# A change to a kernel

A Trainium2 kernel in raw Bass. Each change is traced through the code before it is run; then its result is given, and at the end why.

## The inputs

From the reference program:

~~~python
D_MODEL = 1024
BATCH = 1
SEQ = 128
DEPTH = 2
DEC_BATCH = 1
DEC_SEQ = 512
PAST_LEN = 128
GRID_W = 64
EPS = 1e-6
ROPE_BASE = 10000.0
Q_BLOCK = 128
N_BRANCH = 4
BRANCH_W = D_MODEL // 4
NA_HEADS = 4
NA_HEAD_DIM = 64
NA_KH = 8
NA_KW = 16
MLA_HEADS = 4
MLA_NOPE = 64
MLA_ROPE = 32
MLA_V = 64
MLA_Q_RANK = 384
MLA_KV_RANK = 256
DF_HEADS = 4
DF_HD = 32
DF_V = 64
SSM_HEADS = 4
SSM_P = 64
SSM_GROUPS = 2
SSM_N = 64
SSM_CONV = 3
SSM_CHUNK = 128
SSM_CONV_DIM = SSM_HEADS * SSM_P + 2 * SSM_GROUPS * SSM_N
N_EXPERTS = 16
EXPERT_FF = 1024
CAP_FACTOR = 2
IN_WIDTHS = (NA_HEADS * NA_HEAD_DIM, NA_HEADS * NA_HEAD_DIM, NA_HEADS * NA_HEAD_DIM,
             MLA_Q_RANK, MLA_KV_RANK, MLA_ROPE,
             DF_HEADS * 2 * DF_HD, DF_HEADS * 2 * DF_HD, DF_HEADS * DF_V,
             SSM_HEADS * SSM_P, SSM_HEADS * SSM_P, SSM_GROUPS * SSM_N, SSM_GROUPS * SSM_N, 2 * SSM_HEADS,
             N_BRANCH * D_MODEL)
IN_WIDTH = sum(IN_WIDTHS)
~~~

The reference program's inputs, by name, type and shape:

~~~text
x_prompt: float32 [1, 128, 1024]
x_sample: float32 [1, 512, 1024]
cache_na_k: float32 [1, 2, 128, 4, 64]
cache_na_v: float32 [1, 2, 128, 4, 64]
cache_mla_ckv: float32 [1, 2, 128, 256]
cache_mla_krope: float32 [1, 2, 128, 32]
cache_df_k: float32 [1, 2, 128, 4, 2, 32]
cache_df_v: float32 [1, 2, 128, 4, 64]
state_ssm: float32 [1, 2, 2, 4, 64, 64]
c: float32 [1, 1024]
c_ctx: float32 [1024]
mod_w: float32 [2, 1024, 6144]
mod_b: float32 [2, 6144]
norm1_g: float32 [2, 1024]
norm2_g: float32 [2, 1024]
w_in: float32 [2, 1024, 7080]
na_rel_bias: float32 [2, 4, 15, 31]
mla_q_norm_g: float32 [2, 384]
mla_kv_norm_g: float32 [2, 256]
mla_w_uq: float32 [2, 384, 384]
mla_w_ukv: float32 [2, 256, 512]
df_lambda: float32 [2, 4, 32]
df_subln_g: float32 [2, 64]
ssm_conv_w: float32 [2, 3, 512]
ssm_conv_b: float32 [2, 512]
ssm_dt_bias: float32 [2, 2, 4]
ssm_a_log: float32 [2, 2, 4]
ssm_d: float32 [2, 4]
ssm_norm_g: float32 [2, 256]
w_branch: float32 [2, 4, 256, 1024]
w_out: float32 [2, 1024, 1024]
router_w: float32 [2, 1024, 16]
exp_w_gate: float32 [2, 16, 1024, 1024]
exp_w_up: float32 [2, 16, 1024, 1024]
exp_w_down: float32 [2, 16, 1024, 1024]
final_norm_g: float32 [1024]
~~~

## The kernel

This version passes the check below. Parts that the changes do not touch are left out, as marked.

~~~python
import math
from contextlib import ExitStack, contextmanager
import numpy as np
import concourse.bass as bass
from concourse import mybir
F32 = mybir.dt.float32
F32R = mybir.dt.float32r
ALU = mybir.AluOpType
ACT = mybir.ActivationFunctionType
AXX = mybir.AxisListType.X
P = 128
D = 1024
KD = D // P
SAMPLE, PROMPT, CTX = 512, 128, 128
T = SAMPLE + PROMPT
NT = T // P
KEYS = SAMPLE + CTX + PROMPT
OWN_P = SAMPLE + CTX
DEPTH = 2
GRID_W = 64
ROWS = SAMPLE // GRID_W
EPS = 1e-6
HEADS = 4
# ... lines 24 to 26 left out
SLOTS = CAP_S + CAP_P
QR, KVR, ROPE = 384, 256, 32
# ... lines 29 to 35 left out
class Count:
    def __init__(self, sem):
        self.sem, self.n = sem, 0
    def mark(self, ins):
        self.n += 1
        ins.then_inc(self.sem, 1)
        return self.n
    def link(self, eng, ins):
        self.mark(ins)
        eng.wait_ge(self.sem, self.n)
class Load:
    def __init__(self, sem):
        self.sem, self.n = sem, 0
# ... lines 49 to 58 left out
        def sem(name):
            s = own.enter_context(nc.semaphore(name))
            sems.append(s.num)
            return s
        def sb(name, shape, dt=F32):
            return own.enter_context(nc.sbuf_tensor(name, shape, dt))
        block = ExitStack()
# ... lines 66 to 69 left out
def layer_row(ap, layer):
    names = " ".join(f"d{i}" for i in range(len(ap.shape) - 1))
    first, rest = ("d0", names.split(" ", 1)[1] if " " in names else "")
    return ap[bass.ds(layer, 1)].rearrange(f"l {names} -> (l {first}) {rest}".strip())
def chunk_columns(vec):
    return vec.rearrange("(c p) -> p c", p=P)
C_ID, C_LE, C_GE, C_ROT, C_BLK, C_ONE, C_SLOT, C_WIN = 0, 128, 256, 384, 512, 640, 768, 768 + SLOTS
# ... lines 77 to 81 left out
V_MODB, V_N1, V_N2, V_QG, V_KVG, V_SUB, V_CW, V_CB, V_DTB, V_ALOG, V_SD, V_SG, V_LAM = (
# ... lines 83 to 89 left out
K_NA, K_DF, K_CKV, K_KR, K_N = 0, 2, 4, 6, 7
# ... lines 91 to 99 left out
        g["ps"] = whole.enter_context(nc.psum_tensor("ps", [P, 8, 512], F32))
        g["cst"] = sb("cst", [P, C_END])
        g["x"] = sb("x", [P, KD, T])
        g["h"] = sb("h", [P, KD, T])
        g["vec"] = sb("vec", [P, V_END])
# ... lines 105 to 129 left out
                    tensor(attn, "kt", [P, K_N, KEYS])
                    tensor(attn, "qt", [P, 4, T])
                    tensor(attn, "v", [P, 6, 512])
                    tensor(attn, "cq", [P, 3, T])
# ... lines 134 to 160 left out
IN_RAW, EXPERT_RAW = [P, 2, KD, 2 * P + 4], [P, 4, KD, 512]
FEATURE_UNITS = FEATURE_CHUNKS // 2
def in_unit(i):
    return (i * 2 * P, 2 * P) if i < FEATURE_UNITS else (M_V + (i - FEATURE_UNITS) * IN_RAW[3], IN_RAW[3])
def load_in(sp, io, g, layer, i):
    c, n = in_unit(i)
    sp.dma_start(g["in_raw"][:, i % 2, :, 0:n], layer_row(io["w_mix"], layer).rearrange("(k p) n -> p k n", p=P)[:, :, c:c + n]).then_inc(
# ... lines 168 to 175 left out
def begin(nc, io, g):
    cond, silu, vec = g["cond"], g["silu"], g["vec"]
    with stage(nc) as (block, sem, sb):
# ... lines 179 to 185 left out
        def _(sp):
            sp.dma_start(cond[:], io["cond"]).then_inc(cond_loaded, 16)
            rest.start(sp, g["cst"][:], io["cst"])
            for i in range(MOD_A):
                part.load(sp, i)
            sp.dma_start(vec[:], layer_row(io["vec"], 0)).then_inc(vec_loaded, 16)
            rest.start(sp, g["x"][:], io["x"])
            rest.start(sp, g["fin"][:], io["fin"])
            sp.wait_ge(rest.sem, rest.total)
        @block.scalar
        def _(act):
            act.wait_ge(cond_loaded, 16)
            act.activation(th[:], cond[:], ACT.Tanh, scale=0.5).then_inc(tanh_done, 1)
        @block.tensor
        def _(pe):
            pe.wait_ge(chain.sem, 3)
            for i in range(MOD_A):
                part.products(pe, i)
            pe.wait_ge(rest.sem, 48)
            for i in range(MOD_A):
                part.columns(pe, i)
        @block.vector
        def _(v):
            chain.mark(v.memset(silu[:], 0.0))
            v.wait_ge(tanh_done, 1)
            chain.link(v, v.scalar_tensor_tensor(out=th2[:], in0=th[:], scalar=1.0, in1=cond[:], op0=ALU.add, op1=ALU.mult))
            chain.mark(v.tensor_scalar(silu[:, :, 0:2], th2[:], 0.5, None, ALU.mult))
            for i in range(MOD_A):
                part.copy(v, i)
            v.wait_ge(vec_loaded, 16)
            part.add_bias(v)
            part.gain(v, g["gs1"][:], 8, V_N1)
class Modulation:
    def __init__(self, io, g, layer, name, sem, sb, first, n, width, slots, bank, banks, held=0):
        self.io, self.g, self.layer, self.first, self.n, self.width = io, g, layer, first, n, width
        self.bank, self.banks, self.blocks = bank, banks, width // P
# ... lines 222 to 225 left out
        self.sums_done, self.rows_done, self.cols_done, self.added = (
            sem(name + "_mod_" + k) for k in ("sums_done", "rows_done", "cols_done", "added"))
    def sums(self, i):
        return self.g["ps"][:, self.bank + i % self.banks, 0:P]
    def columns_place(self):
        return self.g["ps"][:, self.bank, 256:256 + 2 * self.blocks * self.n]
    def load(self, sp, i):
        n = len(self.slots)
        if i >= n:
            sp.wait_ge(self.sums_done, i - n + 1)
        src = self.io["mod_w"][bass.ds(self.layer, 1)] if not isinstance(self.layer, int) else self.io["mod_w"][self.layer:self.layer + 1]
        c = self.first * P + i * self.width
        sp.dma_start(self.slots[i % n], src.rearrange("l (k p) n -> p (l k) n", p=P)[:, :, c:c + self.width]).then_inc(
            self.raw_loaded[i % n], 16)
    def products(self, pe, i):
# ... lines 241 to 250 left out
        last.then_inc(self.sums_done, 1)
    def copy(self, v, i):
        v.wait_ge(self.sums_done, i + 1)
# ... lines 254 to 256 left out
    def columns(self, pe, i):
        pe.wait_ge(self.rows_done, i + 1)
        picked = self.g["cst"][:, C_ID:C_ID + P].rearrange("p (q r) -> p q r", q=4)[:, :, 0:2]
# ... lines 260 to 265 left out
    def add_bias(self, v):
        a, z = self.first, self.first + self.blocks * self.n
        v.wait_ge(self.cols_done, self.n)
        v.tensor_tensor(self.g["mod"][:, a:z, :], self.columns_place().rearrange("p (a b) -> p a b", b=2),
                        self.g["vec"][:, V_MODB + a:V_MODB + z].unsqueeze(2).broadcast_to([P, z - a, 2]), ALU.add).then_inc(self.added, 1)
        v.wait_ge(self.added, 1)
    def gain(self, v, out, first, norm_gain):
        v.scalar_tensor_tensor(out=out, in0=self.g["mod"][:, first:first + KD, :], scalar=1.0,
                               in1=self.g["vec"][:, norm_gain:norm_gain + KD].unsqueeze(2).broadcast_to([P, KD, 2]),
# ... lines 275 to 278 left out
QW = T // 4
def norm(nc, g, name, gain, shift, fetch=None, store=None, keep=None, ahead=None):
    ps, x, h, cst = g["ps"], g["x"], g["h"], g["cst"]
    with stage(nc) as (block, sem, sb):
        ms = sb(name + "_ms", [P, QW])
        root = sb(name + "_root", [P, QW])
        rstd = sb(name + "_rstd", [P, QW])
        xn = sb(name + "_xn", [P, 4, T])
        sq_ready, sums_done, ms_ready, root_ready, rstd_ready, spread_done, xn_ready, h_ready = (
            sem(name + s) for s in ("_sq_ready", "_sums_done", "_ms_ready", "_root_ready", "_rstd_ready", "_spread_done", "_xn_ready", "_h_ready"))
        vsq_ready = sem(name + "_vector_sq_ready")
        def quarters(a):
            return a.rearrange("p (q t) -> p q t", q=4)
        sums, spread = ps[:, 4, 0:QW], ps[:, 4:8, 0:QW]
# ... lines 293 to 300 left out
        def _(sp):
            if fetch:
                fetch(sp)
            if ahead:
                for i in range(2, MOD_A):
                    part.load(sp, i)
                sp.dma_start(g["vec"][:], layer_row(io["vec"], next_layer)).then_inc(vec_loaded, 16)
            if keep is not None:
                sp.dma_start(keep, x[:]).then_inc(kept, 16)
                sp.wait_ge(kept, 16)
            if store is not None:
                for k in range(KD):
                    sp.wait_ge(h_ready, k + 1)
                    sp.dma_start(store[:, k], h[:, k]).then_inc(stored, 16)
                sp.wait_ge(stored, 16 * KD)
        @block.scalar
        def _(act):
            for k in range(0, KD, 2):
                act.activation(h[:, k], x[:, k], ACT.Square).then_inc(sq_ready, 1)
            act.wait_ge(ms_ready, 1)
            act.activation(root[:], ms[:], ACT.Sqrt).then_inc(root_ready, 1)
            if shift is not None:
                for k in range(KD):
                    act.wait_ge(xn_ready, k + 1)
                    act.activation(h[:, k, 0:SAMPLE], xn[:, k % 4, 0:SAMPLE], ACT.Identity,
                                   bias=shift[:, k, 0:1], scale=gain[:, k, 0:1]).then_inc(h_ready, 1)
        @block.gpsimd
        def _(pool):
            if shift is not None:
                for k in range(KD):
                    pool.wait_ge(xn_ready, k + 1)
                    pool.tensor_scalar(h[:, k, SAMPLE:T], xn[:, k % 4, SAMPLE:T], gain[:, k, 1:2], shift[:, k, 1:2],
                                       ALU.mult, ALU.add).then_inc(h_prompt_ready, 1)
        @block.tensor
        def _(pe):
            for k in range(KD):
                pe.wait_ge(sq_ready if k % 2 == 0 else vsq_ready, k // 2 + 1)
                for q in range(4):
                    last = pe.matmul(sums[32 * q:32 * q + 32], cst[:, C_ONE:C_ONE + 32], quarters(h[:, k])[:, q],
                                     start=(k == 0), stop=(k == KD - 1))
            last.then_inc(sums_done, 1)
            pe.wait_ge(rstd_ready, 1)
            for q in range(4):
                last = pe.matmul(spread[:, q], cst[32 * q:32 * q + 32, C_ONE:C_ONE + P], rstd[32 * q:32 * q + 32], start=True, stop=True)
            last.then_inc(spread_done, 1)
            if ahead:
                for i in range(MOD_A):
                    part.products(pe, i)
                for i in range(MOD_A):
                    part.columns(pe, i)
        @block.vector
        def _(v):
            for k in range(1, KD, 2):
                v.tensor_tensor(h[:, k], x[:, k], x[:, k], ALU.mult).then_inc(vsq_ready, 1)
            v.wait_ge(sums_done, 1)
            v.tensor_scalar(ms[:], sums, 32.0 * 32.0 / D, 32.0 * 32.0 * EPS, ALU.mult, ALU.add).then_inc(ms_ready, 1)
            v.wait_ge(root_ready, 1)
            v.reciprocal(rstd[:], root[:]).then_inc(rstd_ready, 1)
            v.wait_ge(spread_done, 1)
            for k in range(KD):
                if shift is None:
                    v.scalar_tensor_tensor(out=quarters(h[:, k]), in0=quarters(x[:, k]), scalar=gain[:, k:k + 1], in1=spread,
                                           op0=ALU.mult, op1=ALU.mult).then_inc(h_ready, 1)
                else:
# ... lines 365 to 367 left out
                    v.tensor_tensor(quarters(xn[:, k % 4]), quarters(x[:, k]), spread, ALU.mult).then_inc(xn_ready, 1)
# ... lines 369 to 374 left out
def projections(nc, io, g, layer):
    ps, h = g["ps"], g["h"]
    kt, qt, v_sb, sx, sz = g["kt"], g["qt"], g["v"], g["sx"], g["sz"]
    raw, raw_loaded = g["in_raw"], g["in_raw_loaded"]
    RAW, SPLIT, WV = 2, 2, IN_RAW[3]
    NU = FEATURE_UNITS + 2
    HALF = T // 2
    HALVES = ((0, HALF, 0), (HALF, T, 1))
    def key(c):
        return [(kt[:, c, 0:HALF], 0, HALF, 0), (kt[:, c, HALF:SAMPLE], HALF, SAMPLE, 1), (kt[:, c, OWN_P:KEYS], SAMPLE, T, 1)]
    def conv(c):
        return [(sx[:, c, SX_S:SX_S + HALF], 0, HALF, 0), (sx[:, c, SX_S + HALF:SX_S + SAMPLE], HALF, SAMPLE, 1),
                (sx[:, c, SX_P:SX_P + PROMPT], SAMPLE, T, 1)]
    def plain(buf, c):
        return [(buf[:, c, :], 0, T, 0)]
    places = ([plain(qt, 0), plain(qt, 1), key(K_NA), key(K_NA + 1)] + [plain(g["cq"], c) for c in range(3)]
              + [key(K_CKV), key(K_CKV + 1), key(K_KR), plain(qt, 2), plain(qt, 3), key(K_DF), key(K_DF + 1)]
              + [conv(c) for c in range(4)] + [plain(sz, 0), plain(sz, 1)])
    assert len(places) == FEATURE_CHUNKS
    def width(i):
        return in_unit(i)[1]
    with stage(nc) as (block, sem, sb):
        whi = sb("in_w_hi", [P, SPLIT, KD, WV], F32R)
        wlo = sb("in_w_lo", [P, SPLIT, KD, WV], F32R)
# ... lines 399 to 404 left out
        def _(sp):
            ctx.start(sp, kt[:, :, SAMPLE:OWN_P], layer_row(io["ctx_k"], layer))
            ctx.start(sp, v_sb[:, 4, :], layer_row(io["ctx_v"], layer))
            for i in range(RAW, NU):
                sp.wait_ge(w_lo_ready, i - RAW + 1)
                load_in(sp, io, g, layer, i)
            sp.wait_ge(ctx_loaded, ctx.total)
        @block.tensor
        def _(pe):
# ... lines 414 to 416 left out
            for i in range(FEATURE_CHUNKS):
                s, b = (i // 2) % SPLIT, 2 * (i % 4)
# ... lines 419 to 422 left out
                for k in range(KD):
                    if i == 0:
                        pe.wait_ge(h_lo_ready, k + 1)
                    for a, z, o in HALVES:
                        dst = ps[:, b + o, 0:HALF]
                        pe.matmul(dst, whi[:, s, k, cols], h_hi[:, k, a:z], start=(k == 0), stop=False)
                        pe.matmul(dst, whi[:, s, k, cols], h_lo[:, k, a:z], start=False, stop=False)
                        last = pe.matmul(dst, wlo[:, s, k, cols], h_hi[:, k, a:z], start=False, stop=(k == KD - 1))
                last.then_inc(chunk_done, 1)
            pe.wait_ge(w_lo_ready, NU)
            for t in range(NT):
# ... lines 434 to 437 left out
                for k in range(KD):
                    for o in range(2):
                        s, dst = (FEATURE_UNITS + o) % SPLIT, ps[:, b + o, 0:WV]
                        pe.matmul(dst, h_hi[:, k, toks], whi[:, s, k, :], start=(k == 0), stop=False)
                        pe.matmul(dst, h_hi[:, k, toks], wlo[:, s, k, :], start=False, stop=False)
                        last = pe.matmul(dst, h_lo[:, k, toks], whi[:, s, k, :], start=False, stop=(k == KD - 1))
                last.then_inc(chunk_done, 1)
        def copy_out(eng, odd, copy, done, split):
            for i in range(FEATURE_CHUNKS + NT):
                if i % 2 == odd:
                    eng.wait_ge(chunk_done, i + 1)
                    b = 2 * (i % 4)
                    if i < FEATURE_CHUNKS:
                        for dst, a, z, o in places[i]:
                            if a == 0 and z == T:
                                last = copy(dst.rearrange("p (a b) -> p a b", a=2), ps[:, b:b + 2, 0:HALF])
                            else:
                                last = copy(dst, ps[:, b + o, a - o * HALF:z - o * HALF])
# ... lines 456 to 462 left out
                if i % 2 == 1 and i // 2 + SPLIT < NU:
                    split(i // 2 + SPLIT)
        @block.vector
        def _(v):
            def split_lo(i):
                v.wait_ge(w_hi_ready, i + 1)
                n = width(i)
                v.tensor_tensor(wlo[:, i % SPLIT, :, 0:n], raw[:, i % RAW, :, 0:n],
                                whi[:, i % SPLIT, :, 0:n].bitcast(F32), ALU.subtract).then_inc(w_lo_ready, 1)
            split_lo(0)
            for k in range(KD):
                v.wait_ge(h_hi_ready, k + 1)
                v.tensor_tensor(h_lo[:, k], h[:, k], h_hi[:, k].bitcast(F32), ALU.subtract).then_inc(h_lo_ready, 1)
            split_lo(1)
            copy_out(v, 0, v.tensor_copy, copied_v, split_lo)
        @block.scalar
        def _(act):
            def split_hi(i):
                act.wait_ge(raw_loaded[i % RAW], layer * (16 * NU // RAW) + 16 * (i // RAW + 1))
                if i >= SPLIT:
                    act.wait_ge(chunk_done, 2 * (i - SPLIT + 1))
                n = width(i)
                act.activation(whi[:, i % SPLIT, :, 0:n], raw[:, i % RAW, :, 0:n], ACT.Copy).then_inc(w_hi_ready, 1)
            split_hi(0)
            for k in range(KD):
                act.activation(h_hi[:, k], h[:, k], ACT.Copy).then_inc(h_hi_ready, 1)
            split_hi(1)
            copy_out(act, 1, lambda o, i: act.activation(o, i, ACT.Copy), copied_a, split_hi)
        @block.gpsimd
        def _(pool):
            pool.memset(sx[:, :, 0:1], 0.0)
            pool.memset(sx[:, :, SX_S + SAMPLE:SX_P], 0.0)
            pool.memset(sx[:, :, SXW - 1:SXW], 0.0).then_inc(pads, 1)
def latent_heads(nc, io, g, layer):
    ps, cst, vec, kt, qt, cq = g["ps"], g["cst"], g["vec"], g["kt"], g["qt"], g["cq"]
    qn, qr, kn, mv = g["qn"], g["qr"], g["kn"], g["mv"]
    SPLIT = ((0, SAMPLE, 0), (SAMPLE, T, OWN_P))
    def pair(b, n=T):
        return ps[:, b:b + 2].rearrange("p a b -> p (a b)")[:, 0:n]
# ... lines 502 to 513 stand in the diff
            sem(n) for n in ("up_done", "up_copied", "turned", "rotated"))
        units = []
        for c in range(3):
            dst = qn[:, c, :] if c < 2 else qr[:]
            units.append(([(dst, 0, T)], 3,
                          lambda k, c=c: wuq[:, k, c * P:(c + 1) * P], lambda k, a, z: cq[:, k, a:z], T))
        for c in range(2):
            units.append(([(kn[:, c, :], 0, KEYS)], 2,
                          lambda k, c=c: wukv[:, k, c * P:(c + 1) * P], lambda k, a, z: kt[:, K_CKV + k, a:z], KEYS))
        for t in range(6):
            units.append(([(mv[:, t, :], 0, 256)], 2,
                          lambda k, t=t: kt[:, K_CKV + k, t * P:(t + 1) * P], lambda k, a, z: wukv[:, k, 256 + a:256 + z], 256))
        NU = len(units)
        rots = [kt[:, K_KR, 0:SAMPLE], qt[:, 2, 0:SAMPLE], qt[:, 3, 0:SAMPLE],
# ... lines 528 to 560 stand in the diff
                if r >= 2:
                    pe.wait_ge(rotated, 3 * (r - 2) + 2)
# ... lines 563 to 590 stand in the diff
        @block.vector
        def _(v):
            def rotate(r):
                buf = rots[r]
                v.wait_ge(turned, r + 1)
                if r >= 2:
                    v.wait_ge(rotated, 3 * (r - 2) + 3)
                v.tensor_tensor(xc[:, r % 2], buf, cst[:, C_COS:C_COS + SAMPLE], ALU.mult).then_inc(rotated, 1)
                v.tensor_tensor(xs[:, r % 2], ps[:, 6 + r % 2, :], cst[:, C_SIN:C_SIN + SAMPLE], ALU.mult).then_inc(rotated, 1)
# ... lines 600 to 623 stand in the diff
    def __init__(self, io, g, layer, name, sem, sb, first, bank, th):
        self.io, self.layer, self.first, self.th = io, layer, first, th
        self.h_hi, self.h_lo, self.out = g["h_hi"], g["h_lo"], g["ps"][:, bank, 0:self.HALF]
        self.raw = sb(name + "_gate_raw", [P, 2, self.KH, P])
        self.whi = sb(name + "_gate_w_hi", [P, 3, self.KH, P], F32R)
        self.wlo = sb(name + "_gate_w_lo", [P, 3, self.KH, P], F32R)
        self.raw_loaded = [sem(f"{name}_gate_raw_loaded{i}") for i in range(2)]
        self.stored = [sem(f"{name}_gate_stored{i}") for i in range(3)]
        self.w_hi_ready, self.w_lo_ready, self.first_used, self.half_done, self.tanh_done = (
            sem(name + "_gate_" + n) for n in ("w_hi_ready", "w_lo_ready", "first_used", "half_done", "tanh_done"))
    def load(self, sp, m):
        if m >= 2:
            sp.wait_ge(self.w_lo_ready, m - 1)
        w = layer_row(self.io["w_in"], self.layer)[:, O_GATE:IN_W].rearrange("(k p) n -> p k n", p=P)
        c, kh = self.first + m // 2, m % 2
        sp.dma_start(self.raw[:, m % 2], w[:, kh * self.KH:(kh + 1) * self.KH, c * P:(c + 1) * P]).then_inc(self.raw_loaded[m % 2], 16)
    def store(self, sp, c):
        sp.wait_ge(self.tanh_done, 2 * c + 2)
        sp.dma_start(self.io["gate_rows"][self.first + c], self.th[:, c % 3]).then_inc(self.stored[c % 3], 16)
    def wait_stored(self, sp, n):
        for i in range(3):
            sp.wait_ge(self.stored[i], 16 * len(range(i, n, 3)))
    def split_hi(self, act, m):
        act.wait_ge(self.raw_loaded[m % 2], 16 * (m // 2 + 1))
        if m >= 3:
            c, kh = divmod(m - 3, 2)
            if kh == 0:
                act.wait_ge(self.first_used, c + 1)
            else:
                act.wait_ge(self.half_done, 2 * c + 2)
        act.activation(self.whi[:, m % 3], self.raw[:, m % 2], ACT.Copy).then_inc(self.w_hi_ready, 1)
    def split_lo(self, v, m):
        v.wait_ge(self.w_hi_ready, m + 1)
        v.tensor_tensor(self.wlo[:, m % 3], self.raw[:, m % 2], self.whi[:, m % 3].bitcast(F32), ALU.subtract).then_inc(self.w_lo_ready, 1)
    def half(self, pe, j):
        c, o = divmod(j, 2)
# ... lines 660 to 681 left out
def attention(nc, io, g, layer):
    ps, cst, vec, kt, qt, br = g["ps"], g["cst"], g["vec"], g["kt"], g["qt"], g["br"]
    qn, qr, kn, mv, vv, bias = g["qn"], g["qr"], g["kn"], g["mv"], g["v"], g["bias"]
    NA, MLA, DF = range(3)
    units = []
    def add(branch, hd, t, comp, pair):
        lo, c = 64 * (hd % 2), hd // 2
        if branch == NA:
            parts = [(qt[lo:lo + 64, c, :], kt[lo:lo + 64, K_NA + c, :])]
        elif branch == MLA:
            parts = [(qn[lo:lo + 64, c, :], kn[lo:lo + 64, c, :]),
                     (qr[32 * hd:32 * hd + 32, :], kt[32 * hd:32 * hd + 32, K_KR, :])]
        else:
            d0 = lo + 32 * comp
            parts = [(qt[d0:d0 + 32, 2 + c, :], kt[d0:d0 + 32, K_DF + c, :])]
        vals = mv[:, :, 64 * hd:64 * hd + 64] if branch == MLA else \
            vv[:, :, (256 if branch == DF else 0) + 64 * hd:(256 if branch == DF else 0) + 64 * hd + 64]
        units.append(dict(branch=branch, hd=hd, t=t, comp=comp, parts=parts, vals=vals, pair=pair,
# ... lines 700 to 703 left out
    for branch in (NA, MLA):
        for c in range(HEADS // 2):
# ... lines 706 to 708 left out
    for hd in range(HEADS):
# ... lines 710 to 733 left out
    with stage(nc) as (block, sem, sb):
        biased = kt[:, K_CKV:K_CKV + 2, 0:OWN_P]
        prob, pt = g["x"][:, 0:4], g["x"][:, 4:8]
        gates = Gates(io, g, layer, "attention", sem, sb, 0, gate_bank, g["cq"])
# ... lines 738 to 755 left out
        def _(pe):
# ... lines 757 to 775 left out
            def turn(u):
# ... lines 777 to 779 left out
                for b in range(length(u) // P):
                    last = pe.transpose(ps[:, 4:6].rearrange("p a b -> p (a b)")[:, b * P:(b + 1) * P],
                                        prob[:, u % 4, b * P:(b + 1) * P], cst[:, C_ID:C_ID + P])
# ... lines 783 to 807 left out
        def _(sp):
            gates.load(sp, 0)
            gates.load(sp, 1)
            for c in range(ATTENTION_GATES):
                for m in (2 * c + 2, 2 * c + 3):
                    if m < NG:
                        gates.load(sp, m)
                gates.store(sp, c)
            gates.wait_stored(sp, ATTENTION_GATES)
        @block.scalar
        def _(act):
            act.wait_ge(lam_sum_ready, 1)
            act.activation(le[:], ls[:], ACT.Exp).then_inc(lam_exp_ready, 1)
            def exponent(u):
# ... lines 822 to 829 left out
                act.activation(prob[:, u % 4, 0:n], src, ACT.Exp, bias=nm[:, u % 4:u % 4 + 1],
                               scale=1.0 if x["biased"] else x["scale"],
                               accum_out=rowsum[:, u % 4:u % 4 + 1]).then_inc(exp_done, 1)
            def copy_turned(u):
# ... lines 834 to 838 left out
                act.activation(pt[:, o % 4, 0:n], ps[:, 4:6].rearrange("p a b -> p (a b)")[:, 0:n],
                               ACT.Copy).then_inc(turned_copied, 1)
# ... lines 841 to 854 left out
        def _(v):
            lam = vec[:, V_LAM:V_LAM + 128].rearrange("p (a b d) -> p a b d", a=2, b=2)
            chain.link(v, v.tensor_tensor(lp[:], lam[:, :, 0, :], lam[:, :, 1, :], ALU.mult))
            v.tensor_reduce(ls[:], lp[:], AXX, ALU.add).then_inc(lam_sum_ready, 1)
            v.wait_ge(lam_exp_ready, 1)
            chain.link(v, v.tensor_tensor(ld[:], le[:, 1:2], le[:, 0:1], ALU.subtract))
            chain.link(v, v.tensor_tensor(neglam[:], ld[:], vec[:, V_LI:V_LI + 1], ALU.subtract))
            def add_bias(u):
# ... lines 863 to 868 left out
                chain.mark(v.scalar_tensor_tensor(
                    out=biased[:, u % 2, 0:SAMPLE], in0=src[:, 0:SAMPLE], scalar=x["scale"],
                    in1=bias[:, x["hd"], off:off + ROWS, :].rearrange("p a b -> p (a b)"), op0=ALU.mult, op1=ALU.add))
                v.tensor_scalar(biased[:, u % 2, SAMPLE:n], src[:, SAMPLE:n], x["scale"], None, ALU.mult).then_inc(scores_read, 1)
            def maximum(u):
# ... lines 874 to 882 left out
                chain.link(v, v.tensor_reduce(mx[:, u % 4:u % 4 + 1], src, AXX, ALU.max))
                v.tensor_scalar(nm[:, u % 4:u % 4 + 1], mx[:, u % 4:u % 4 + 1], -1.0 if x["biased"] else -x["scale"],
                                None, ALU.mult).then_inc(neg_max_ready, 1)
            def normalise(u):
# ... lines 887 to 889 left out
                chain.link(v, v.reciprocal(r, rowsum[:, u % 4:u % 4 + 1]))
                if x["comp"] == 1:
                    chain.link(v, v.tensor_tensor(r, r, neglam[:, 0:1], ALU.mult))
# ... lines 893 to 918 left out
def ssm(nc, io, g, layer):
    ps, cst, vec, sx, sz, br = g["ps"], g["cst"], g["vec"], g["sx"], g["sz"], g["br"]
# ... lines 921 to 923 left out
    with stage(nc) as (block, sem, sb):
# ... lines 925 to 966 left out
        EARLY = 3
        def gate_slots(s):
            first = EARLY + 2 * s
            return [j for j in (first, first + 1) if j < NG]
        @block.sync
        def _(sp):
            sp.dma_start(state[:, 0], layer_row(io["state"], layer)).then_inc(state_loaded, 16)
            gates.load(sp, 0)
            gates.load(sp, 1)
            for c in range(NG // 2):
                for m in (2 * c + 2, 2 * c + 3):
                    if m < NG:
                        gates.load(sp, m)
                gates.store(sp, c)
            gates.wait_stored(sp, NG // 2)
            sp.wait_ge(y_added, 2 * NS)
            sp.dma_start(layer_row(io["new_state"], layer), state[:, 1]).then_inc(state_out, 16)
            sp.wait_ge(state_out, 16)
        @block.scalar
        def _(act):
# ... lines 987 to 992 left out
            act.activation(dsq, df, ACT.Square).then_inc(df_sq_ready, 1)
            act.wait_ge(df_ms_ready, 1)
            act.activation(drstd, drstd, ACT.Sqrt).then_inc(df_root_ready, 1)
# ... lines 996 to 1003 left out
            for t in range(NT):
                act.wait_ge(tok_turned, t + 1)
                act.activation(xtok[:, t, :], ps[:, tok_bank(t), 0:384], ACT.Copy).then_inc(tok_copied, 1)
            def repeat(s):
# ... lines 1008 to 1010 left out
                act.activation(arep[:, s % 2], a8[:, t, 4 * dr:4 * dr + 4].unsqueeze(2).broadcast_to([P, 4, P]),
                               ACT.Copy).then_inc(rep_ready, 1)
# ... lines 1013 to 1039 left out
            act.activation(ysq, y, ACT.Square).then_inc(ysq_ready, 1)
            act.wait_ge(yms_ready, 1)
            act.activation(yroot, yms, ACT.Sqrt).then_inc(yroot_ready, 1)
        @block.gpsimd
        def _(pool):
            for s, (dr, t) in enumerate(steps):
                pool.wait_ge(dec_ready, 2 * s + 1)
                if s >= 2:
                    pool.wait_ge(y_done, s - 1)
                for gr in range(2):
                    lo = 64 * gr
                    pool.tensor_tensor(cts[lo:lo + 64, s % 2], e0[lo:lo + 64, s % 3, 2 * gr:2 * gr + 2, :],
                                       xc[lo:lo + 64, 3, pcol(t):pcol(t) + P].unsqueeze(1).broadcast_to([64, 2, P]),
                                       ALU.mult).then_inc(cts_ready, 1)
        @block.tensor
        def _(pe):
# ... lines 1056 to 1093 left out
            def outputs(s):
# ... lines 1095 to 1099 left out
                def dst(hd):
# ... lines 1101 to 1123 left out
        def _(v):
            link = lambda ins: chain.link(v, ins)
# ... lines 1126 to 1128 left out
            for c in range(4):
# ... lines 1130 to 1139 left out
                ins = v.scalar_tensor_tensor(out=xc[:, c], in0=sx[:, c, 2:2 + CW], scalar=w[2], in1=xc[:, c], op0=ALU.mult, op1=ALU.add)
# ... lines 1141 to 1206 left out
            def update(s):
# ... lines 1208 to 1214 left out
                for gr in range(2):
                    lo = 64 * gr
                    for m in range(2):
                        hd = 2 * gr + m
                        st = state[lo:lo + 64, t // 4, dr, m, :]
                        ins = v.scalar_tensor_tensor(out=st, in0=st, scalar=e0[lo:lo + 64, s % 3, hd, lc:lc + 1],
# ... lines 1221 to 1241 left out
            v.tensor_scalar(yms, ps[:, 2:4].rearrange("p a b -> p (a b)")[:, 0:T], 1.0 / 256, EPS, ALU.mult, ALU.add).then_inc(yms_ready, 1)
# ... lines 1243 to 1247 left out
def merge(nc, io, g, layer):
    ps, x, h, mod = g["ps"], g["x"], g["h"], g["mod"]
    RAW, SPLIT, PER, THS, PAIRS = 4, 4, 2, 4, 3
    chunks = [(n, d) for n in range(4) for d in range(KD)]
    NC = len(chunks)
    NU = (NC + KD) // PER
    HALF = T // 2
    HALVES = ((0, HALF, 0), (HALF, T, 1))
    PIECES = ((0, 0, HALF, 0), (0, HALF, SAMPLE, 1), (1, SAMPLE, T, 1))
    def pair(b):
        return ps[:, b:b + 2, 0:HALF]
    def halves(a):
        return a.rearrange("p (a b) -> p a b", a=2)
    with stage(nc) as (block, sem, sb):
# ... lines 1262 to 1271 left out
        after = {EVERY * i + FIRST: i for i in range(part.n)}
# ... lines 1273 to 1290 left out
        def _(sp):
# ... lines 1292 to 1326 left out
            for i in range(2):
                sp.wait_ge(part.sums_done, part.n - 1 + i)
# ... lines 1329 to 1332 left out
        def _(pe):
# ... lines 1334 to 1354 left out
            for d in range(KD):
# ... lines 1356 to 1367 left out
                last.then_inc(out_done, 1)
        @block.scalar
        def _(act):
            def split_hi(c):
                act.wait_ge(raw_loaded[c // PER % RAW], 16 * (c // PER // RAW + 1))
                last = c - SPLIT
                if last >= NC:
                    act.wait_ge(out_done, last - NC + 1)
# ... lines 1376 to 1378 left out
                act.activation(hi, src, ACT.Copy).then_inc(w_hi_ready, 1)
            def mix_split_hi(d):
# ... lines 1381 to 1383 left out
                act.activation(bm_hi[:, mix_slot(d)], mix[:, d], ACT.Copy).then_inc(mix_hi_ready, 1)
            def branch_hi(k):
                act.activation(bm_hi[:, k], h[:, k], ACT.Copy).then_inc(br_hi_ready, 1)
# ... lines 1387 to 1401 left out
        def _(v):
# ... lines 1403 to 1419 left out
            for u, (n, d) in enumerate(chunks):
                v.wait_ge(th_loaded[u % THS], 16 * (u // THS + 1))
                v.wait_ge(proj_done, u + 1)
                dst = mix[:, d] if n == 0 else th[:, u % THS]
# ... lines 1424 to 1438 left out
            for d in range(KD):
                v.wait_ge(out_done, d + 1)
# ... lines 1441 to 1446 left out
def router(nc, io, g, layer):
    ps, cst, h, htok, pos, aff = g["ps"], g["cst"], g["h"], g["htok"], g["pos"], g["aff"]
    with stage(nc) as (block, sem, sb):
# ... lines 1450 to 1468 left out
        def _(sp):
            sp.dma_start(rw[:], layer_row(io["router_w"], layer).rearrange("(k p) n -> p k n", p=P)).then_inc(rw_loaded, 16)
            for u in range(2):
                load_expert(sp, io, g, layer, 0, u // 2, u % 2, u)
            sp.wait_ge(zero_ready, 1)
            for t in range(NT):
                sp.dma_start(io["sum_rows"][t * P:(t + 1) * P, :], zero[:]).then_inc(rows_out, 16)
            for t in range(NT):
                sp.wait_ge(tok_copied, t + 1)
                sp.dma_start(io["tok_rows"][t * P:(t + 1) * P, :], htok[:, t, :]).then_inc(rows_out, 16)
            for u in range(2, EXPERT_RAW[1]):
                load_expert(sp, io, g, layer, 0, u // 2, u % 2, u)
            sp.wait_ge(rows_out, 16 * 2 * NT)
        @block.gpsimd
        def _(pool):
            pool.memset(zero[:], 0.0).then_inc(zero_ready, 1)
# ... lines 1485 to 1513 left out
        def _(act):
            act.wait_ge(arg_ready, 1)
            act.activation(e[:], e[:], ACT.Exp).then_inc(exp_done, 1)
            for t in range(NT):
                act.wait_ge(tok_turned, t + 1)
                act.activation(htok[:, t, :], ps[:, 2 * (t % 2):2 * (t % 2) + 2].rearrange("p a b -> p (a b)"),
                               ACT.Copy).then_inc(tok_copied, 1)
        @block.vector
        def _(v):
            link = lambda ins: chain.link(v, ins)
# ... lines 1524 to 1529 left out
            v.tensor_tensor(e[:], logits, mx[:].unsqueeze(2).broadcast_to([P, NT, NE]), ALU.subtract).then_inc(arg_ready, 1)
# ... lines 1531 to 1533 left out
            v.tensor_tensor(aff[:, :, 0:NE], e[:], rc[:].unsqueeze(2).broadcast_to([P, NT, NE]), ALU.mult).then_inc(aff_ready, 1)
# ... lines 1535 to 1547 left out
class LoopCount:
    def __init__(self, sem, i, per, base=0):
        self.sem, self.i, self.per, self.base, self.n = sem, i, per, base, 0
    def mark(self, ins):
        self.n += 1
        ins.then_inc(self.sem, 1)
    def link(self, eng, ins):
        self.mark(ins)
        eng.wait_ge(self.sem, self.i * self.per + (self.base + self.n))
def choose(nc, io, g):
    ps, cst, htok, pos, aff = g["ps"], g["cst"], g["htok"], g["pos"], g["aff"]
    rows, weight = g["rows"], g["weight"]
    with stage(nc) as (block, sem, sb):
# ... lines 1561 to 1565 left out
        def _(v):
            v.tensor_copy(info[:, :, :, 0], cst[:, C_TOK:C_TOK + NT].unsqueeze(2).broadcast_to([P, NT, NE]))
            v.tensor_copy(info[:, :, :, 3], cst[:, C_TOK:C_TOK + NT].unsqueeze(2).broadcast_to([P, NT, NE]))
            v.tensor_copy(info[:, :, :, 1], aff[:, :, 0:NE]).then_inc(info_ready, 1)
            v.wait_ge(info_ready, 1)
            v.tensor_tensor(info[:, :, :, 2], aff[:, :, 0:NE], info[:, :, :, 1].bitcast(F32), ALU.subtract).then_inc(info_ready, 1)
            for e in range(NE):
                if e >= 4:
                    v.wait_ge(picked, e - 3)
                v.tensor_tensor(pick[:, e % 4], cst[:, C_SLOT:C_SLOT + SLOTS].unsqueeze(1).broadcast_to([P, NT, SLOTS]),
                                pos[:, :, e:e + 1].broadcast_to([P, NT, SLOTS]), ALU.is_equal).then_inc(pick_ready, 1)
            v.wait_ge(picked, NE)
            found = ps[0:SLOTS, 0, 0:4 * NE].rearrange("p (a b) -> p a b", b=4)
            v.tensor_copy(rows[:], found[:, :, 0])
            v.tensor_reduce(weight[:], found[:, :, 1:3], AXX, ALU.add).then_inc(slots_done, 1)
        @block.tensor
        def _(pe):
            pe.wait_ge(info_ready, 2)
            for e in range(NE):
                pe.wait_ge(pick_ready, e + 1)
                for t in range(NT):
                    last = pe.matmul(ps[0:SLOTS, 0, 4 * e:4 * e + 4], pick[:, e % 4, t, :], info[:, t, e, :],
                                     start=(t == 0), stop=(t == NT - 1))
                last.then_inc(picked, 1)
def experts(nc, io, g, layer):
    ps, cst, rows, weight = (g[n] for n in ("ps", "cst", "rows", "weight"))
    RAW, SPLIT, KH = EXPERT_RAW[1], 4, KD // 2
# ... lines 1593 to 1596 left out
    def pair(b, rows_, n):
        return ps[0:rows_, b:b + 2].rearrange("p a b -> p (a b)")[:, 0:n]
# ... lines 1599 to 1604 left out
    with stage(nc) as (block, sem, sb):
# ... lines 1606 to 1667 left out
        def _(pe):
# ... lines 1669 to 1707 left out
            pe.sem_inc(split_free, SPLIT)
# ... lines 1709 to 1715 left out
        def _(act):
            def split_hi(e, q, j, u):
                i = part(j, u)
                act.wait_ge(raw_loaded[i % RAW], layer * (16 * NE * UNITS // RAW) + (q * (16 * 2 * UNITS // RAW) + 16 * (i // RAW + 1)))
                for kh in range(2):
                    act.wait_ge(split_free, halves(e, u) + (kh + 1))
                    act.activation(whi[:, (2 * i + kh) % SPLIT], raw[:, i % RAW, KH * kh:KH * kh + KH], ACT.Copy).then_inc(hi_ready, 1)
            def tokens_hi(nth, j):
                act.wait_ge(xe_turned, nth)
                act.activation(xhi[:, j].rearrange("p (a b) c -> p a (b c)", a=2), turned(4), ACT.Copy).then_inc(xhi_ready, 1)
            def gate(multiplied):
                act.wait_ge(split_free, multiplied + SPLIT)
                act.activation(hid, pair(0, SLOTS, FF), ACT.Tanh, scale=0.5).then_inc(gate_tanh, 1)
            def expert(e, q, j, before_last, last_one):
# ... lines 1730 to 1734 left out
                act.activation(hhi[:].rearrange("p (a b) c -> p a (b c)", a=2), turned(6), ACT.Copy).then_inc(hhi_ready, 1)
# ... lines 1736 to 1743 left out
                act.wait_ge(split_free, halves(e, DOWN0 if last_one else UNITS) + SPLIT)
# ... lines 1745 to 1759 left out
        def _(v):
# ... lines 1761 to 1771 left out
            def gate(nth):
                v.wait_ge(gate_tanh, nth)
                v.scalar_tensor_tensor(out=hid, in0=hid, scalar=1.0, in1=pair(0, SLOTS, FF), op0=ALU.add, op1=ALU.mult).then_inc(gated, 1)
            def expert(e, q, j, before_last, last_one):
                if not last_one:
                    split_lo(e, j, NEXT0)
                v.wait_ge(split_free, halves(e, NEXT0) + SPLIT)
# ... lines 1779 to 1805 left out
def add_experts(nc, io, g, layer):
    ps, cst, x, mod = g["ps"], g["cst"], g["x"], g["mod"]
    with stage(nc) as (block, sem, sb):
# ... lines 1809 to 1812 left out
        def _(sp):
            for t in range(NT):
                sp.dma_start(tok[:, t, :], io["sum_rows"][t * P:(t + 1) * P, :]).then_inc(loaded[t], 16)
        @block.tensor
        def _(pe):
            for t in range(NT):
                pe.wait_ge(loaded[t], 16)
                if t >= 4:
                    pe.wait_ge(x_added, t - 3)
                for k in range(KD):
                    last = pe.transpose(ps[:, 2 * (t % 4) + k // 4, (k % 4) * P:(k % 4 + 1) * P],
                                        tok[:, t, k * P:(k + 1) * P], cst[:, C_ID:C_ID + P])
                last.then_inc(tok_turned, 1)
        @block.vector
        def _(v):
            for t in range(NT):
                grp = int(t == NT - 1)
                v.wait_ge(tok_turned, t + 1)
                for k in range(KD):
                    dst = x[:, k, t * P:(t + 1) * P]
                    last = v.scalar_tensor_tensor(out=dst, in0=ps[:, 2 * (t % 4) + k // 4, (k % 4) * P:(k % 4 + 1) * P],
                                                  scalar=mod[:, 40 + k, grp:grp + 1], in1=dst, op0=ALU.mult, op1=ALU.add)
                last.then_inc(x_added, 1)
def finish(nc, io, g):
    norm(nc, g, "nf", g["fin"], None, store=io["y"])
def constants():
# ... lines 1839 to 1854 left out
    at = np.where(f[:, None] < quarter, (tok // GRID_W)[None, :], (tok % GRID_W)[None, :]).astype(np.float32)
# ... lines 1856 to 1861 left out
def lay_out(a):
    L = DEPTH
# ... lines 1864 to 1901 left out
    bias = np.zeros((L, P, HEADS, 16, GRID_W), rel.dtype)
# ... lines 1903 to 1910 left out
def collect(r):
    y, nk, nv, ns = (np.asarray(r[f"out_{n}"]) for n in OUTS)
    L = DEPTH
# ... lines 1914 to 1925 left out
    io = {n: nc.dram_tensor(f"in_{n}", a.shape, mybir.dt.from_np(a.dtype), kind="ExternalInput").ap() for n, a in arrays.items()}
    for n, shape in OUTS.items():
        io[n] = nc.dram_tensor(f"out_{n}", shape, F32, kind="ExternalOutput").ap()
    for n in ("tok_rows", "sum_rows"):
        io[n] = nc.dram_tensor(n, (T, D), F32).ap()
# ... lines 1931 to 1935 left out
~~~

## The check

Each version is built for the chip and then run in the instruction-level simulator with its race detector on. The run must end, and the outputs must be finite and agree with the reference within bounds. A version can fail by a data race, a semaphore race, a deadlock, NaN or inf, wrong values, a read of memory that it has not written, or a refusal by the build. The simulator fills memory that was never written with NaN and refuses most reads of bytes that still belong to an earlier tile. The race detector takes semaphore waits and drains, with what follows from them, as order. Queue order serves between TensorE's matmuls and transposes, except in the row-tile case below; on another engine it does not order a compute instruction's write after an earlier compute instruction's read, whatever the distance. It also counts as data races, when nothing orders them, two engines on one PSUM bank and 32-partition quadrant, reads included; two matmuls from different row tiles of one tiling mode into one bank and quadrant; and two Pool instructions in which different Q7 cores both read or both write the same 16 partitions, the cores being counted from each operand's start partition. A wait on an engine's compute instruction covers its earlier compute instructions. Most reads of SBUF or PSUM bytes last written under another tensor's name are refused, padding included.

## Change 1, to the kernel above

~~~diff
--- before.py
+++ after.py
@@ -502,12 +502,19 @@
     with stage(nc) as (block, sem, sb):
         wuq = sb("wuq", [P, 3, 384])
         wukv = sb("wukv", [P, 2, 512])
-        sq, rstd = g["x"][:, 0:5], g["x"][:, 5:7]
+        sq = g["x"][:, 0:5]
+        ms, root, rstd = (g["x"][:, i, 0:2 * QW].rearrange("p (n t) -> p n t", n=2) for i in (5, 6, 7))
         xc = sb("rot_cos", [P, 2, SAMPLE])
         xs = sb("rot_sin", [P, 2, SAMPLE])
         up = Load(sem("up_weights_loaded"))
-        sq_ready, sums_done, ms_ready, root_ready, out_done = (
-            sem(n) for n in ("lat_sq_ready", "lat_sums_done", "lat_ms_ready", "lat_root_ready", "prompt_out_done"))
+        sq_ready, sums_done, ms_ready, root_ready, rstd_ready, spread_done, out_done = (
+            sem(n) for n in ("lat_sq_ready", "lat_sums_done", "lat_ms_ready", "lat_root_ready", "lat_rstd_ready", "lat_spread_done",
+                             "prompt_out_done"))
+        QS, QP = SAMPLE // 4, PROMPT // 4
+        def spread(n):
+            return ps[:, 0:4, n * QW:n * QW + QS], ps[:, 0:4, n * QW + QS:(n + 1) * QW]
+        def quarters(a):
+            return a.rearrange("p (q t) -> p q t", q=4)
         normed = Count(sem("lat_normed"))
         bias_loaded, bias_ready = sem("bias_loaded"), sem("bias_ready")
         up_done, up_copied, turned, rotated = (
@@ -528,33 +535,29 @@
                 kt[:, K_DF, 0:SAMPLE], kt[:, K_DF + 1, 0:SAMPLE], qr[:, 0:SAMPLE]]
         @block.sync
         def _(sp):
-            sp.dma_start(g["bias"][:], layer_row(io["bias"], layer)).then_inc(bias_loaded, 16)
             up.start(sp, wuq[:], layer_row(io["w_uq"], layer).rearrange("(k p) n -> p k n", p=P))
             up.start(sp, wukv[:], layer_row(io["w_ukv"], layer).rearrange("(k p) n -> p k n", p=P))
-            sp.wait_ge(normed.sem, 1 + 3 + 1 + 4)
+            sp.dma_start(g["bias"][:], layer_row(io["bias"], layer)).then_inc(bias_loaded, 16)
+            sp.wait_ge(normed.sem, 6 + 4)
             sp.dma_start(layer_row(io["new_k"], layer), kt[:, :, OWN_P:KEYS]).then_inc(out_done, 16)
             sp.dma_start(layer_row(io["new_v"], layer), g["v"][:, 5, :]).then_inc(out_done, 16)
             sp.wait_ge(out_done, 32)
-        @block.gpsimd
-        def _(pool):
-            pool.wait_ge(bias_loaded, 16)
-            flat = g["bias"][:].rearrange("p a b c -> p (a b) c")
-            pool.tensor_tensor(flat, flat, cst[:, C_WIN:C_WIN + GRID_W].unsqueeze(1).broadcast_to([P, HEADS * 16, GRID_W]),
-                               ALU.add).then_inc(bias_ready, 1)
         @block.scalar
         def _(act):
             for c in range(3):
-                act.activation(sq[:, c, :], cq[:, c, :], ACT.Square)
+                last = act.activation(sq[:, c, :], cq[:, c, :], ACT.Square)
+            last.then_inc(sq_ready, 1)
             for c in range(2):
                 for a, z, ka in SPLIT:
                     last = act.activation(sq[:, 3 + c, a:z], kt[:, K_CKV + c, ka:ka + z - a], ACT.Square)
             last.then_inc(sq_ready, 1)
-            act.wait_ge(ms_ready, 2)
-            act.activation(rstd, rstd, ACT.Sqrt).then_inc(root_ready, 1)
+            for n in range(2):
+                act.wait_ge(ms_ready, n + 1)
+                act.activation(root[:, n], ms[:, n], ACT.Sqrt).then_inc(root_ready, 1)
             for i in range(NU):
                 act.wait_ge(up_done, i + 1)
                 for dst, a, z in units[i][0]:
-                    act.activation(dst, pair(2 * (i % 3), z), ACT.Copy).then_inc(up_copied, 1)
+                    act.activation(dst, pair(2 * ((i + 2) % 3), z), ACT.Copy).then_inc(up_copied, 1)
         @block.tensor
         def _(pe):
             def turn_rotary(r):
@@ -563,28 +566,36 @@
                 pe.matmul(ps[:, 6 + r % 2, :], cst[:, C_ROT:C_ROT + P], rots[r], start=True, stop=True).then_inc(turned, 1)
             turn_rotary(0)
             turn_rotary(1)
-            pe.wait_ge(sq_ready, 1)
-            for b, chunks in ((0, (0, 1, 2)), (2, (3, 4))):
-                for a, z, bank in ((0, SAMPLE, b), (SAMPLE, T, b + 1)):
+            for n, chunks in ((0, (0, 1, 2)), (1, (3, 4))):
+                pe.wait_ge(sq_ready, n + 1)
+                for first, width, at in ((0, QS, 0), (SAMPLE, QP, QS)):
                     for c in chunks:
-                        last = pe.matmul(ps[:, bank, 0:z - a], cst[:, C_ONE:C_ONE + P], sq[:, c, a:z],
-                                         start=(c == chunks[0]), stop=(c == chunks[-1]))
-            last.then_inc(sums_done, 1)
-            for r in range(2, len(rots) - 1):
-                turn_rotary(r)
+                        for q in range(4):
+                            last = pe.matmul(ps[32 * q:32 * q + 32, 4 + n, at:at + width], cst[:, C_ONE:C_ONE + 32],
+                                             sq[:, c, first + q * width:first + (q + 1) * width], start=(c == chunks[0]), stop=(c == chunks[-1]))
+                last.then_inc(sums_done, 1)
+            for n in range(2):
+                pe.wait_ge(rstd_ready, n + 1)
+                for q in range(4):
+                    last = pe.matmul(ps[:, q, n * QW:(n + 1) * QW], cst[32 * q:32 * q + 32, C_ONE:C_ONE + P], rstd[32 * q:32 * q + 32, n],
+                                     start=True, stop=True)
+                last.then_inc(spread_done, 1)
             pe.wait_ge(up.sem, 32)
-            pe.wait_ge(normed.sem, 1 + 3)
             for i, (dsts, nk, lhs, rhs, n) in enumerate(units):
-                b = 2 * (i % 3)
-                if i == 3:
-                    pe.wait_ge(normed.sem, 1 + 3 + 1 + 4)
+                b = 2 * ((i + 2) % 3)
+                if i == 1:
+                    pe.wait_ge(normed.sem, 6 + 4)
                 if i >= 3:
                     pe.wait_ge(up_copied, i - 2)
                 for a in range(0, n, 512):
                     z = min(n, a + 512)
                     for k in range(nk):
+                        if i == 0 and a == 0:
+                            pe.wait_ge(normed.sem, 2 * (k + 1))
                         last = pe.matmul(ps[:, b + a // 512, 0:z - a], lhs(k), rhs(k, a, z), start=(k == 0), stop=(k == nk - 1))
                 last.then_inc(up_done, 1)
+                if i < 3:
+                    turn_rotary(2 + i)
                 if i == 4:
                     pe.wait_ge(up_copied, 3)
                     turn_rotary(len(rots) - 1)
@@ -600,24 +611,26 @@
                 v.wait_ge(rotated, 3 * r + 2)
                 v.tensor_tensor(buf, xc[:, r % 2], xs[:, r % 2], ALU.add).then_inc(rotated, 1)
             rotate(0)
-            rotate(1)
-            v.wait_ge(sums_done, 1)
-            v.tensor_scalar(rstd[:, 0, :], pair(0), 1.0 / QR, EPS, ALU.mult, ALU.add).then_inc(ms_ready, 1)
-            v.tensor_scalar(rstd[:, 1, :], pair(2), 1.0 / KVR, EPS, ALU.mult, ALU.add).then_inc(ms_ready, 1)
-            rotate(2)
-            v.wait_ge(root_ready, 1)
-            normed.link(v, v.reciprocal(rstd[:, 0], rstd[:, 0]))
-            for c in range(3):
-                normed.mark(v.scalar_tensor_tensor(out=cq[:, c, :], in0=cq[:, c, :], scalar=vec[:, V_QG + c:V_QG + c + 1],
-                                                   in1=rstd[:, 0, :], op0=ALU.mult, op1=ALU.mult))
-            normed.link(v, v.reciprocal(rstd[:, 1], rstd[:, 1]))
-            for c in range(2):
-                for a, z, ka in SPLIT:
-                    dst = kt[:, K_CKV + c, ka:ka + z - a]
-                    normed.mark(v.scalar_tensor_tensor(out=dst, in0=dst, scalar=vec[:, V_KVG + c:V_KVG + c + 1],
-                                                       in1=rstd[:, 1, a:z], op0=ALU.mult, op1=ALU.mult))
-            for r in range(3, len(rots)):
+            for n, width in ((0, QR), (1, KVR)):
+                v.wait_ge(sums_done, n + 1)
+                v.tensor_scalar(ms[:, n], ps[:, 4 + n, 0:QW], 32.0 * 32.0 / width, 32.0 * 32.0 * EPS, ALU.mult, ALU.add).then_inc(ms_ready, 1)
+            for n in range(2):
+                v.wait_ge(root_ready, n + 1)
+                v.reciprocal(rstd[:, n], root[:, n]).then_inc(rstd_ready, 1)
+            v.wait_ge(spread_done, 2)
+            for n, first, chunks in ((0, V_QG, 3), (1, V_KVG, 2)):
+                for c in range(chunks):
+                    for (a, z, ka), r in zip(SPLIT, spread(n)):
+                        dst = cq[:, c, a:z] if n == 0 else kt[:, K_CKV + c, ka:ka + z - a]
+                        normed.mark(v.scalar_tensor_tensor(out=quarters(dst), in0=quarters(dst), scalar=vec[:, first + c:first + c + 1],
+                                                           in1=r, op0=ALU.mult, op1=ALU.mult))
+            for r in range(1, len(rots) - 1):
                 rotate(r)
+            v.wait_ge(bias_loaded, 16)
+            flat = g["bias"][:].rearrange("p a b c -> p (a b) c")
+            v.tensor_tensor(flat, flat, cst[:, C_WIN:C_WIN + GRID_W].unsqueeze(1).broadcast_to([P, HEADS * 16, GRID_W]),
+                            ALU.add).then_inc(bias_ready, 1)
+            rotate(len(rots) - 1)
 class Gates:
     KH = KD // 2
     HALF = T // 2
~~~

### Trace

1. Hunks in order, using T=640, SAMPLE=512, PROMPT=128, OWN_P=640, KEYS=768, QW=160.
 - Setup: `sq` stays x[:,0:5]. `ms, root, rstd` become [P,2,160] views of x chunks 5, 6, 7. New semaphores are `rstd_ready` and `spread_done`; new helpers are `spread(n)` and `quarters`. QS=128, QP=32.
 - Sync: the bias DMA moves behind the two weight loads, and the wait becomes `normed` 10.
 - Pool: the block is removed, and its bias add goes to Vector.
 - Scalar: `sq_ready` is incremented twice, Sqrt is done per n, and unit i uses bank pair `2 * ((i + 2) % 3)`.
 - Tensor: sums go to 32-partition strips in banks 4 and 5, the spread goes to banks 0-3, per-k `normed` waits are added, and rotary turns 2-4 move in among the units.
 - Vector: rotate(0), statistics, normalisation, rotate(1..4), bias add, rotate(5).

2. New views. Do they destroy live data or read unwritten bytes? The only chunk newly touched is x[:,7]. The next use of x printed is `prob, pt = g["x"][:, 0:4], g["x"][:, 4:8]` in attention, which overwrites it anyway. The order of stages is left out. `ms` is written in full before Sqrt reads it, `root` before the reciprocal and `rstd` before PE, all under the name x. The rearrange splits 320 as 2×160. No SBUF is added.

3. Squares and sums. Scalar squares cq chunks 0-2 and increments to 1; four more squares cover CKV columns 0:512 and 640:768 and increment to 2. PE waits for 1 for n=0 and 2 for n=1, so every `sq` byte it reads is written and ordered.
 Destinations for n=0 are ps[32q:32q+32, 4, 0:128], then 128:160. For q=3 the moving slices are sq[:,c,384:512] and sq[:,c,608:640]. Shapes are [128,32] stationary, 128 or 32 columns moving, and a 32-partition output.

4. Does the second segment's `start` spoil the first? By the Trainium skill's PSUM page, `first_mm` clears the bits, not the data, over the bank × written quadrants. The segment loop is outside the chunk loop, so columns 0:128 have finished all three chunks before columns 128:160 start. In the second segment, each quadrant starts at c=0 and then accumulates c=1 and 2 on its own columns. The interleaved q values are different quadrants with independent bits. They are column tiles with full K, not row tiles. The sums are right.

5. Statistics chain.
 - Vector waits `sums_done` 1 and reads bank 4 while PE may be writing bank 5: different banks. At 2 it reads bank 5.
 - Scalar waits `ms_ready` n+1, then takes Sqrt from ms[:,n] to root[:,n].
 - Vector waits `root_ready` n+1, then writes rstd[:,n] and increments `rstd_ready`.
 - PE waits `rstd_ready` n+1.
 Arithmetic: ms = 1024·(sum/width + EPS), root = 32·sqrt, rstd = 1/(32·sqrt). The spread sums 32 equal rows times ones and yields 1/sqrt. Widths 384 and 256 go with n=0 and n=1. The factors cancel.

6. Spread matmuls: `ps[:, q, n * QW:(n + 1) * QW]` from `rstd[32 * q:32 * q + 32, n]`. Four row tiles are used; can two of them meet in one bank? Row tile q always writes bank q, for n=0 in columns 0:160 and for n=1 in 160:320. So each bank has one row tile, and the n=1 start does not erase the finished n=0 data. Vector waits `spread_done` 2 before reading, so no read overlaps the n=1 writes.

7. Layout on the way back. `spread(1)` gives banks 0:4, columns 160:288 and 288:320. The views are [P,4,128] and [P,4,32]; `quarters(dst)` makes 512 columns 4×128 and 128 columns 4×32. Sample token 128q+t went to strip q, column t; prompt token 32q+t went to strip q, column 128+t. These are the same q and t that come back. Each instruction has a single PSUM tensor input, and the output is SBUF.
 In place, `cq` and CKV are overwritten after Scalar squared them: `spread_done` 2 follows `sums_done`, which followed `sq_ready` 2. Ordered.

8. `normed` counts: 3 chunks × 2 parts = 6, then 2×2 = 4, total 10. Unit 0 waits 2, 4, 6 at k=0, 1, 2, exactly when chunk k has both parts written. Its second pass, a=512, needs no more. Unit 1 waits 10, which also covers units 3-10 that read CKV. Sync's wait of 10 covers the prompt columns 640:768 it stores; rotations write only 0:512. All increments come from Vector, which the Trainium skill gives as a strict FIFO queue.

9. Unit banks, with b = 4, 0, 2, 4, 0, 2, …:
 - Unit 0 writes 4 and 5. Vector's reads there precede the awaited `normed` increments.
 - Unit 1 writes 0 and 1, and unit 2 writes 2 and 3, after `normed` 10, hence after every spread read. That chain also orders them after the row-tiled spread writes.
 - Unit 3 returns to 4, 5 after `up_copied` 1. Unit 4 goes to 0, 1 after 2. Unit 10 uses b=2*(12%3)=0 after 8, and unit 7, with b=0, is the eighth copy.
 Scalar's copy uses the same expression. Each unit has one destination, so the counts are one per unit.

10. Could the moved rotations deadlock? The six buffers have turns 0 and 1 up front.
 - After unit 0, turn 2 waits `rotated` 2, already given by rotate(0), the first Vector work; bank 6 is read by then.
 - Unit 1 waits `normed` 10, which Vector reaches after only the spread.
 - Turn 3 waits 5, from rotate(1), needing `turned` 2. Bank 7 is free by then.
 - Turn 4 after unit 2 waits 8, from rotate(2), needing turn 3 in count.
 - After unit 4: `up_copied` 3, then turn 5 waits 11 from rotate(3), which needs `turned` 4. Those exist.
 - rotate(4) needs `turned` 5, and rotate(5) needs 6.
 No cycle. For rotate(2), `rotated` 3 protects xc[0] and xs[0].

11. Is qr rotated before it is copied? It is unit 2's destination. `up_copied` 3 precedes turn 5, whose `turned` 6 precedes rotate(5). Vector's write is therefore after Scalar's write and PE's read.

12. Bias add on Vector. It waits `bias_loaded` 16, the full count of one DMA. Both inputs are SBUF from partition 0, so there is no quadrant mismatch, and the output is in place element for element. `bias_ready` has no wait printed in this stage. The use is in attention, a separate stage; the stage helper's close is left out, so that closing order cannot be traced here. Sync's DMA waits for nothing on Vector, so it cannot stall.

13. Weight loads: both are on `up.sem`, and PE waits for the total of 32 before unit 0, so reordering with the bias DMA changes nothing. Names: loop variable `r` in the normalisation is rebound before `for r in range(1, …)`, and `rotate` takes its own parameter.

14. Weighing: no fault followed from any step. The riskiest new access is the reuse of banks 0-3 by row-tiled spread and then by units 1 and 2. It is closed by `pe.wait_ge(normed.sem, 6 + 4)` at i == 1, together with one row tile per bank. The remaining doubt is the stage closing that is not printed. The forecast is a pass.

Verdict before the run: it passes the check (chance of passing: 88 in 100).

### Result

The version passed the check. It also gave the right result on a Trainium2 chip.

## Why change 1 passed

A near version failed with a data race:

~~~text
PsumBankConflict: PSUM bank conflict (core 0): PE WRITE(ps) and the earlier DVE READ(ps) both use PSUM bank 0, partitions 0-31, and nothing orders them: the earlier instruction is DVE instruction #85 and engine PE is only synchronized with DVE instructions through #79.
[cut]
~~~

From that version to this one:

~~~diff
--- before.py
+++ after.py
@@ -618,6 +618,6 @@
                 v.wait_ge(root_ready, n + 1)
                 v.reciprocal(rstd[:, n], root[:, n]).then_inc(rstd_ready, 1)
+            v.wait_ge(spread_done, 2)
             for n, first, chunks in ((0, V_QG, 3), (1, V_KVG, 2)):
-                v.wait_ge(spread_done, n + 1)
                 for c in range(chunks):
                     for (a, z, ka), r in zip(SPLIT, spread(n)):
~~~

The easiest place to break is banks 0-3, which the two spread passes share. The n=0 pass writes columns 0:160 and the n=1 pass columns 160:320 of the same banks, over all 128 partitions. PE starts the second pass on `pe.wait_ge(rstd_ready, n + 1)`, which covers Vector's reciprocals but none of its later spread reads. Vector therefore must not read the n=0 columns until the second pass is complete. `v.wait_ge(spread_done, 2)` ensures that.

The near version waited for `spread_done, n + 1` inside the loop. At n=0 a value of 1 let Vector read banks 0-3 while PE could still write the n=1 columns there. The message reports a PE write against DVE read #85 in bank 0, partitions 0-31, with PE synchronized with DVE only through #79. The pair is likely an n=1 spread matmul and an n=0 normalisation read. Later units are guarded by `normed`: unit 1, the first to write bank 0, waits for 10.

The deciding rule is in the message and on the Trainium skill's PSUM page: two engines collide per bank and 32-partition quadrant, disjoint columns included. The page rates this a hardware error, with wrong read data.

The trace in hindsight. The forecast was right. Step 6 decided it: "Vector waits `spread_done` 2 before reading, so no read overlaps the n=1 writes" is the protection that the near version lacks. Step 14 named the later bank reuse and the wait at i == 1 as the riskiest access; the near run shows the thinner margin lies at the spread wait of step 6. Recounted: `normed` reaches 6 + 4 = 10, there are 11 units, unit 10 uses bank 0 after the eighth copy, and turns 2 to 5 wait for 2, 5, 8 and 11. Steps 2 and 12 left stage order and the closing of the stage to unprinted lines; the pass settles that doubt for this run.

When one engine fills the same PSUM banks in several passes and another engine reads them, check that the reader waits for the last pass into those banks, or that the writer waits for the reads before its next pass, even where each pass has its own columns.
